# A change to a kernel

A Trainium2 kernel in raw Bass. Each change is traced through the code before it is run; then its result is given, and at the end why.

## The inputs

From the reference program:

~~~python
D_MODEL = 2048
BATCH = 1
SEQ = 256
DEPTH = 1
MIX_WIDTH = D_MODEL
ATTN_WIDTH = MIX_WIDTH // 2
LRU_WIDTH = MIX_WIDTH - ATTN_WIDTH
HEAD_DIM = 64
N_Q_HEADS = ATTN_WIDTH // HEAD_DIM
N_KV_HEADS = 4
Q_PER_KV = N_Q_HEADS // N_KV_HEADS
WINDOW = 128
BLOCK = 128
ROPE_THETA = 10000.0
LRU_BLOCK = 64
N_LRU_BLOCKS = LRU_WIDTH // LRU_BLOCK
CONV_WIDTH = 4
CONV_PAD_LEFT = 2
CONV_PAD_RIGHT = CONV_WIDTH - 1 - CONV_PAD_LEFT
LRU_C = 8.0
PEER_HEADS = 8
PEER_QDIM = 256
PEER_HALF = PEER_QDIM // 2
N_KEYS = 128
N_EXPERTS = N_KEYS * N_KEYS
PEER_TOPK = 16
PEER_CHUNK = 128
EPS = 1e-6
NEG = -1e30
Q_COLS = N_Q_HEADS * HEAD_DIM
KV_COLS = N_KV_HEADS * HEAD_DIM
IN_COLS = Q_COLS + 2 * KV_COLS + 2 * LRU_WIDTH
DEPTH_2 = 2
N_A_LAYERS = DEPTH_2 // 2
N_B_LAYERS = DEPTH_2 - N_A_LAYERS
SSD_EXPAND = 2
SSD_D_INNER = SSD_EXPAND * D_MODEL
SSD_HEAD_DIM = 64
SSD_N_HEADS = SSD_D_INNER // SSD_HEAD_DIM
SSD_N_GROUPS = 8
SSD_HEADS_PER_GROUP = SSD_N_HEADS // SSD_N_GROUPS
def setup_inputs(seed=0):
    out = dict(first_inputs(seed))
    for name, value in second_inputs(seed + 1).items():
        if name != "x":
            out[name + "_2"] = value
    return out
def setup_inputs(seed=0):
    import zlib
    import numpy as np
    out = dict(_drawn_inputs(seed))
    spreads = {}
    factors = {'sink': 8.0,
     'fwd_ba': 8.0,
     'fwd_bx': 8.0,
     'bwd_ba': 8.0,
     'bwd_bx': 8.0,
     'g_attn_out': 4.927,
     'g_lru_out': 5.356,
     'g_ffn': 8.0,
     'ada_b_2': 6.647,
     'ln_g_2': 3.938,
     'ln_b_2': 4.016,
     'a_conv_b_2': 8.0,
     'a_D_2': 8.0,
     'a_norm_g_2': 8.0}
    for name, (base, spread) in spreads.items():
        noise = np.random.default_rng([zlib.crc32(name.encode()), seed]).standard_normal(out[name].shape)
        drawn = base * np.exp(spread * noise) if base else spread * noise
        out[name] = __import__('jax').numpy.asarray(drawn.astype(out[name].dtype))
    for name, factor in factors.items():
        out[name] = (out[name] * factor).astype(out[name].dtype)
    return out
~~~

## The kernel

This version passes the check below. Parts that the changes do not touch are left out, as marked.

~~~python
from contextlib import ExitStack
import numpy as np
import concourse.bass as bass
from concourse import mybir
ALU = mybir.AluOpType
ACT = mybir.ActivationFunctionType
AX = mybir.AxisListType
F32 = mybir.dt.float32
F32R = mybir.dt.float32r
BF16 = mybir.dt.bfloat16
U32 = mybir.dt.uint32
ds = bass.ds
P = 128
S = 256
TT = S // P
D = 2048
KC = D // P
TILE = 1024
EPS = 1e-6
LN_EPS = 1e-5
ALPHA = 4.0 ** 0.25
NQ, HD, NKV = 16, 64, 4
QC = NQ * HD
KVC = 2 * NKV * HD
LRU = 1024
LC = LRU // P
PH = 8
NK = 128
TOPK = 16
QUARTERS = 4
EB = NK // QUARTERS
ADA = 512
DI = 4096
SG, SN, SHEADS = 8, 128, 64
XC = DI // P
BC = XC + 2 * SG
DG, DH = 3, 8
NEG = -1e30
class Columns:
    def __init__(self):
        self.at, self.n = {}, 0
    def add(self, name, width):
        self.at[name] = self.n
        self.n += width
    def __getitem__(self, name):
        return self.at[name]
PC = Columns()
# ... lines 48 to 55 left out
CC = Columns()
for _name, _w in [("ident", P), ("ones", P), ("iota", P), ("iota16", TOPK)]:
    CC.add(_name, _w)
CW = Columns()
for _name, _w in [("cos", TT * 32), ("sin", TT * 32), ("window", TT * S)]:
    CW.add(_name, _w)
CD = Columns()
for _name, _w in [("d0", DG * P), ("d1", DG * S), ("slopes", DG * DH)]:
    CD.add(_name, _w)
STREAM = [
# ... lines 66 to 70 left out
FIRST_BODY = {}
BODIES = 0
# ... lines 73 to 75 left out
NB = dict(STREAM)
class Chain:
    def __init__(self, eng, sem):
        self.eng, self.sem, self.n = eng, sem, 0
        self.offset = None
    def __call__(self, instruction):
        self.post(instruction)
        self.wait()
    def post(self, instruction):
        instruction.then_inc(self.sem, 1)
        self.n += 1
    def wait(self, back=0):
        n = self.n - back
        self.eng.wait_ge(self.sem, n if self.offset is None else self.offset + n)
    def loop(self, j, per):
        self.start, self.per = self.n, per
        self.offset = j * per
    def end(self, trips):
        assert self.n - self.start == self.per, (self.n - self.start, self.per)
        self.n = self.start + self.per * trips
        self.offset = None
def build(nc, a, out):
    ctx = ExitStack()
    with ctx:
        def psum(name, shape, dt=F32):
            return ctx.enter_context(nc.psum_tensor(name, shape, dt))
        def sb(name, shape, dt=F32, group=None):
            return (group or ctx).enter_context(nc.sbuf_tensor(name, shape, dt))
        names = {}
        def sem(name):
            if name not in names:
                names[name] = ctx.enter_context(nc.semaphore(name))
            return names[name]
        PS = psum("PS", [P, 8, 512])
        X = sb("X", [P, TT, D])
# ... lines 111 to 141 left out
        rtmp = sc
        sinkb = sb("sinkb", [P, NQ], F32, attn)
        sm = sb("sm", [P, 8, 2, 4], F32, attn)
        attn.close()
        lru = ExitStack()
        wbd = sb("wbd", [P, 4, LC, P], F32, lru)
        rr = sb("rr", [P, LC, S], F32, lru)
        ii = sb("ii", [P, LC, S], F32, lru)
        aa = sb("aa", [P, LC, S], F32, lru)
        hh = sb("hh", [P, 2, LC, S], F32, lru)
        spl = sb("spl", [P, 8, 2 * LC], F32, lru)
        rstdb = sb("rstdb", [P, 2, S], F32, lru)
        lru.close()
        mixer.close()
        peer = ExitStack()
        slotsT = sb("slotsT", [P, 3, S], F32, peer)
        hid0 = sb("hid0", [P, EB, S], F32, peer)
        route = ExitStack()
        pqT = sb("pqT", [P, 2 * PH, S], F32, route)
        score = sb("score", [P, TT * 2 * PH, NK], F32, route)
        topv = sb("topv", [P, TT * 2 * PH, TOPK], F32, route)
        topi = sb("topi", [P, TT * 2 * PH, TOPK], U32, route)
        topf = sb("topf", [P, TT * 2 * PH, TOPK], F32, route)
        cand = sb("cand", [P, TT * PH, TOPK, TOPK], F32, route)
        skT = cand[:, 0:PH, :, :].rearrange("p g x y -> p (g x y)").rearrange("p (i n) -> p i n", n=NK)
        pick = sb("pick", [P, TT * PH, TOPK], F32, route)
        seli = sb("seli", [P, TT * PH, TOPK], U32, route)
        selh = sb("selh", [P, 2, TT * PH, TOPK], U32, route)
        self_ = sb("self_", [P, 2, TT * PH, TOPK], F32, route)
        slots = sb("slots", [P, 3, TT * PH, TOPK], F32, route)
        rsum = sb("rsum", [P, TT * PH], F32, route)
        route.close()
        experts = ExitStack()
        hid1 = sb("hid1", [P, EB, S], F32, experts)
        hid = [hid0, hid1]
        hot1 = sb("hot1", [P, 2, 8, NK], F32, experts)
        hot2 = sb("hot2", [P, 2, 8, 2 * EB], F32, experts)
        ada = sb("ada", [P, 3, ADA], F32, experts)
        ada_acc = sb("ada_acc", [P, 2, 3, ADA], F32, experts)
        geluT = xtmp
        experts.close()
        final = ExitStack()
        row = sb("row", [P, D], F32, final)
        final.close()
        peer.close()
        ssd = ExitStack()
        xbc = sb("xbc", [P, BC, S], F32, ssd)
        cbuf = sb("cbuf", [P, 2, S], F32, ssd)
        w_dt = sb("w_dt", [P, KC, SHEADS], F32, ssd)
        causal = sb("causal", [P, P], F32, ssd)
        causal_b = sb("causal_b", [P, P], BF16, ssd)
        ident_b = sb("ident_b", [P, P], BF16, ssd)
        dts = sb("dts", [SHEADS, 8, S], F32, ssd)
        dtn = sb("dtn", [P, TT, SHEADS], F32, ssd)
# ... lines 196 to 210 left out
        Y = sb("Y", [P, TT, D], F32, norms)
# ... lines 212 to 232 left out
        ACT_BLOCKS = {"gate": 0, "w_pq": 8, "up0": 24, "up1": 56, "up2": 88, "up3": 120, "z": 152, "k2": 184, "q2": 208}
        DVE_BLOCKS = {"rec": 0, "xbc": 8}
        CHUNKS = {"w_out": 0, "down0": 16, "down1": 48, "down2": 80, "down3": 112, "a_out": 144, "b_out": 176}
# ... lines 236 to 238 left out
        def one(tensor, i):
            return tensor[:, ds(i, 1), :].rearrange("p a s -> p (a s)")
        def tile_source(name, j, u):
            if name in ("w_out", "a_out", "b_out"):
                return a[name][2 * j + u // 2][:, (u % 2) * TILE:(u % 2 + 1) * TILE]
            if name[:-1] in ("up", "down"):
                return a[("u" if name[:-1] == "up" else "v") + "_emb"][4 * j + (2 * EB * int(name[-1]) + u)]
            return a[name][4 * j + u]
# ... lines 247 to 251 left out
            def weight(name, j, u):
                first = name == STREAM[0][0] and type(j) is int
                if not first:
                    sp.wait_ge(lo_done, 4 * (j + FIRST_BODY[name]) + u - 3)
                sp.dma_start(raw[:, u, :], tile_source(name, j, u)).then_inc(raw_loaded[u], 16)
# ... lines 257 to 269 left out
        def _(pool):
# ... lines 271 to 276 left out
                for half in range(2):
                    pool.dma_start(wbd[64 * half:64 * half + 64, kind, :, 64 * half:64 * half + 64],
                                   a["gate_w"][kind, half]).then_inc(sem("bd_loaded"), 16)
            pool.wait_ge(sem("x1_done"), 1)
            pool.dma_start(skT, a["skT"]).then_inc(sem("keys_loaded"), 16)
            def low(body, u):
                pool.wait_ge(hi_done, 4 * body + u + 1)
                pool.tensor_tensor(w_lo[:, u, :], raw[:, u, :], w_hi[:, u, :].bitcast(F32), ALU.subtract)\
                    .then_inc(lo_done, 1)
            def lows(name):
                pool.wait_ge(lo_done, 4 * (FIRST_BODY[name] + 1))
                with pool.Fori(0, NB[name]) as j:
                    for u in range(4):
                        low(j + (FIRST_BODY[name] + 1), u)
            lows("up0")
            pool.wait_ge(sem("route_over"), 1)
            def slot_gates(n, n_before, width, r):
                o = hot2[:, r, :, 0:width]
                pool.wait_ge(sem("keys_matched"), n + (n_before + 1))
                pool.tensor_tensor(o, o, slotsT[:, 2, ds(8 * n, 8)].unsqueeze(2).to_broadcast([P, 8, width]), ALU.mult)\
                    .then_inc(sem("hot2_done"), 1)
            def ada_tiles(seg, k, buffer):
                for q in range(3):
                    pool.wait_ge(sem("ada_used"), 3 * k + (48 * seg + q + 1))
                    pool.dma_start(buffer[:, q, :], a["ada_w"][3 * k + (48 * seg + q)])\
                        .then_inc(sem(f"ada_loaded{q}"), 16)
            with pool.Fori(0, 16) as j:
                for r in range(2):
                    slot_gates(2 * j + r, 0, 2 * EB, r)
            for quarter in range(QUARTERS):
                if quarter:
                    with pool.Fori(0, 16) as k:
                        ada_tiles(2 * quarter - 1, k, ada)
                        if quarter < QUARTERS - 1:
                            for r in range(2):
                                slot_gates(2 * k + r, 32 * quarter, EB, r)
                with pool.Fori(0, 16) as k:
                    ada_tiles(2 * quarter, k, ada)
# ... lines 315 to 321 left out
            with pool.Fori(0, SG) as g:
                pool.wait_ge(sem("xs_turned"), g + 1)
                pool.tensor_copy(xs_st[:, :, :], xbc[:, ds(4 * g, 4), :]).then_inc(sem("xs_staged"), 1)
                pool.wait_ge(sem("cb_product"), g + 1)
                pool.tensor_copy(b_st[:, :], one(xbc, g + XC)).then_inc(sem("b_staged"), 1)
                pool.wait_ge(sem("group_done"), g + 1)
                pool.tensor_copy(pick_h[:, :, :], cc[0:SHEADS, ds(8 * g + CC["ident"], 8)].unsqueeze(2)
                                 .to_broadcast([SHEADS, 8, P])).then_inc(sem("heads_staged"), 1)
                for i in range(2):
                    ada_tiles(7, 2 * g + i, ada_z)
# ... lines 332 to 348 left out
        def _(pe):
            def three(o, w_h, w_l, x_h, x_l, start, stop):
                pe.matmul(o, w_h, x_h, start=start, stop=False, skip_group_check=True)
                pe.matmul(o, w_h, x_l, start=False, stop=False, skip_group_check=True)
                return pe.matmul(o, w_l, x_h, start=False, stop=stop, skip_group_check=True)
            def block_product(name, j, b, o):
                for h in range(2):
                    u = 2 * b + h
                    pe.wait_ge(lo_done, 4 * j + (4 * FIRST_BODY[name] + u + 1))
                    for k in range(8):
                        w = slice(k * P, k * P + P)
                        last = three(o, w_hi[:, u, w], w_lo[:, u, w], xt_hi[:, 8 * h + k, :], xt_lo[:, 8 * h + k, :],
                                     h == 0 and k == 0, h == 1 and k == 7)
                    last.then_inc(tile_used, 1)
            def channel_blocks(name, free, before):
                with pe.Fori(0, NB[name]) as j:
                    for b in range(2):
                        pe.wait_ge(free, 2 * j + before + b + 1)
                        block_product(name, j, b, PS[:, b, 0:S])
# ... lines 368 to 401 left out
            def all_rows(name):
                rows_body(name, 0, True, False)
                if NB[name] > 2:
                    with pe.Fori(1, NB[name] - 1) as j:
                        rows_body(name, j, False, False)
                rows_body(name, NB[name] - 1, False, True)
            def turn(n, by):
                for c in range(KC):
                    if c >= 8:
                        pe.wait_ge(xt_lo_done, KC * n + c - 7)
                    for tt in range(TT):
                        last = pe.matmul(PS[:, c % 8, tt * P:tt * P + P], X[:, tt, c * P:c * P + P], by(tt),
                                         start=True, stop=True)
                    last.then_inc(xt_turned, 1)
# ... lines 416 to 437 left out
            def scores(n):
                tt, g = steps[n]
                if n >= 2:
                    pe.wait_ge(sem("scores_read"), n - 1)
                for i in range(2):
                    for par in range(2):
                        h = slice(64 * par, 64 * par + 64)
                        last = pe.matmul(PS[:, 2 * (n % 2) + par, i * S:i * S + S],
                                         qT[h, 2 * g + i, tt * P:tt * P + P], kT[h, g, :], start=True, stop=True)
                last.then_inc(sem("scores_done"), 1)
# ... lines 448 to 495 left out
            pe.wait_ge(sem("keys_loaded"), 16)
            pe.wait_ge(act_free, 2 + ACT_BLOCKS["w_pq"] + 16)
            for tt in range(TT):
                for i in range(2 * PH):
                    last = pe.matmul(PS[:, 4 * tt + i // 4, (i % 4) * NK:(i % 4 + 1) * NK],
                                     pqT[:, i, tt * P:tt * P + P], skT[:, i, :], start=True, stop=True)
            last.then_inc(sem("keys_scored"), 1)
            pe.wait_ge(sem("scores_out"), 2)
            channel_blocks("up0", act_free, ACT_BLOCKS["up0"])
            pe.wait_ge(sem("slots_done"), 1)
            for what in range(3):
                for tt in range(TT):
                    last = pe.transpose(PS[:, 2 + what, tt * P:tt * P + P],
                                        slots[:, what, tt * PH:(tt + 1) * PH, :].rearrange("p h k -> p (h k)"), ident)
            last.then_inc(sem("slots_turned"), 1)
            pe.wait_ge(sem("route_over"), 1)
            pe.sem_inc(sem("gates_spread"), 2)
            def spread(n, n_before, width, r):
                pe.wait_ge(sem("hot1_done"), n + (n_before + 1))
                pe.wait_ge(sem("hot2_done"), n + (n_before + 1))
                pe.wait_ge(sem("gates_out"), n + (n_before + 1))
                for t in range(8):
                    last = pe.matmul(PS[:, 4 + r, t * width:(t + 1) * width], hot1[:, r, t, :], hot2[:, r, t, 0:width],
                                     start=True, stop=True, skip_group_check=True)
                last.then_inc(sem("gates_spread"), 1)
            with pe.Fori(0, 16) as j:
                for r in range(2):
                    pe.wait_ge(sem("gates_applied"), 2 * j + (r + 1))
                    spread(2 * j + r, 0, 2 * EB, r)
            for quarter in range(QUARTERS):
                up, down = f"up{quarter}", f"down{quarter}"
                if quarter:
                    with pe.Fori(0, 16) as j:
                        for b in range(2):
                            pe.wait_ge(act_free, 2 * j + (ACT_BLOCKS[up] + b + 1))
                            block_product(up, j, b, PS[:, b, 0:S])
                            if quarter < QUARTERS - 1:
                                spread(2 * j + b, 32 * quarter, EB, b)
                pe.wait_ge(sem("gates_applied"), 34)
                pe.wait_ge(sem("gates_out"), 2 + 32 * min(quarter + 1, 3))
                pe.wait_ge(act_free, 2 + ACT_BLOCKS[up] + EB)
                all_rows(down)
                pe.wait_ge(sem("x2_done"), quarter + 1)
# ... lines 539 to 570 left out
            with pe.Fori(0, SG) as g:
# ... lines 572 to 581 left out
                pe.matmul(PS[:, 2, S:S + P], b_st[:, P:S],
                          xbc[:, ds(g + XC + SG, 1), P:S].rearrange("p a s -> p (a s)"),
                          start=True, stop=True, skip_group_check=True).then_inc(sem("cb_product"), 1)
                def decays(k):
                    pe.wait_ge(sem("decays_read"), 8 * g + k + 1)
# ... lines 587 to 595 left out
                    pe.matmul(PS[:, o, S:S + P], ident_b[:, :], causal_b[:, :], start=False, stop=True,
                              skip_group_check=True).then_inc(sem("decays_spread"), 1)
                pe.wait_ge(sem("heads_staged"), g + 1)
                decays(0)
                for k in range(8):
# ... lines 601 to 625 left out
                    pe.matmul(PS[h, o, P:S], xd[:, 1, k * 64:k * 64 + 64], mm_[:, k % 2, S:S + P],
                              start=False, stop=True, skip_group_check=True).then_inc(sem("y_product"), 1)
            pe.wait_ge(sem("ada_used"), 48 * 8 + 3)
            for q in range(3):
# ... lines 630 to 642 left out
            def gate_rows(layer):
                for c in range(KC):
                    pe.wait_ge(sem("dcol_done"), KC * layer + c + 1)
                    pe.matmul(PS[:, c // 4, (c % 4) * P:(c % 4 + 1) * P], ones, dcol[:, c % 2, :],
                              start=True, stop=True, skip_group_check=True).then_inc(sem("gate_spread"), 1)
            pe.wait_ge(sem("y_copied"), 1)
            gate_rows(0)
# ... lines 650 to 702 left out
        def _(act):
            def high(body, u, first=False):
                act.wait_ge(raw_loaded[u], 16 * (body + 1))
                if not first:
                    act.wait_ge(tile_used, 4 * body + u - 3)
                act.activation(w_hi[:, u, :], raw[:, u, :], ACT.Copy).then_inc(hi_done, 1)
            def bodies(name, evac=None, start=0, n=None, last=False):
                n = NB[name] if n is None else n
                with act.Fori(start, start + n) as j:
                    for u in range(4):
                        if not last:
                            high(j + FIRST_BODY[name] + 1, u)
                        if evac and u % 2 == 1:
                            act.wait_ge(tile_used, 4 * (j + FIRST_BODY[name]) + u + 1)
                            evac(2 * j + u // 2, u // 2)
            def stage(name, source, k, s, body):
                act.wait_ge(tile_used, 4 * body + 2 * s + 2)
                act.activation(st_hi[:, s, :], source(k), ACT.Copy).then_inc(stage_hi_done, 1)
            def rows_bodies(name, source):
                f = FIRST_BODY[name]
                n = NB[name]
                act.wait_ge(tile_used, 4 * f)
                for s in range(2):
                    act.activation(st_hi[:, s, :], source(s), ACT.Copy).then_inc(stage_hi_done, 1)
                with act.Fori(0, n - 1) as j:
                    for u in range(4):
# ... lines 729 to 734 left out
            def turned(n, scale, bias=None):
                for c in range(KC):
                    act.wait_ge(xt_turned, KC * n + c + 1)
                    act.activation(xt_hi[:, c, :], PS[:, c % 8, 0:S], ACT.Identity, scale=scale(c),
                                   bias=bias(c) if bias else 0.0).then_inc(xt_hi_done, 1)
            def root(o, i, scale, eps):
                return act.activation(o, i, ACT.Sqrt, scale=scale, bias=pc[:, PC[eps]:PC[eps] + 1])
# ... lines 742 to 760 left out
            act.wait_ge(tile_used, 24)
            act.activation(kvn[:, :, :], PS[:, 4:6, :], ACT.Copy).then_inc(sem("qkv_out"), 1)
            bodies("gate", lambda i, b: act.activation(
                one(gateT, i), PS[:, b, 0:S],
# ... lines 765 to 767 left out
            act.activation(qT[:, :, :].rearrange("p c s -> p (c s)"), PS[:, 0:4, :].rearrange("p b n -> p (b n)"),
                           ACT.Copy).then_inc(sem("qkT_done"), 1)
            act.activation(kT[:, :, :].rearrange("p c s -> p (c s)"), PS[:, 4:6, :].rearrange("p b n -> p (b n)"),
                           ACT.Copy).then_inc(sem("qkT_done"), 1)
            for n in range(8):
                act.wait_ge(sem("max_done"), n + 1)
# ... lines 774 to 783 left out
                act.activation(pT[:, :, :].rearrange("p c s -> p (c s)"), PS[:, 4:6, :].rearrange("p b n -> p (b n)"),
                               ACT.Copy).then_inc(sem("pT_done"), 1)
            act.wait_ge(sem("attn_out"), 8)
            for tt in range(TT):
# ... lines 788 to 833 left out
            root(stat[:, 2:4], stat[:, 0:2], 1.0 / D, "eps").then_inc(sem("rms_root"), 1)
            turned(1, lambda c: pc[:, PC["g_ffn"] + c:PC["g_ffn"] + c + 1])
            bodies("w_pq", lambda i, b: act.activation(
                one(pqT, i), PS[:, b, 0:S], ACT.Copy).then_inc(act_free, 1))
            act.wait_ge(sem("keys_scored"), 1)
            for tt in range(TT):
                last = act.activation(score[:, tt * 16:(tt + 1) * 16, :].rearrange("p c s -> p (c s)"),
                                      PS[:, 4 * tt:4 * tt + 4, :].rearrange("p b n -> p (b n)"), ACT.Copy)
                last.then_inc(sem("scores_out"), 1)
            act.activation(silu_c[:, :], pc[:, PC["cond"]:PC["cond"] + KC], ACT.Silu).then_inc(sem("silu_c_done"), 1)
            bodies("up0", lambda i, b: act.activation(
                one(hid0, i), PS[:, b, 0:S], ACT.Gelu_apprx_tanh).then_inc(act_free, 1))
            act.wait_ge(sem("pick_shifted"), 1)
            act.activation(pick[:, :, :], pick[:, :, :], ACT.Exp).then_inc(sem("pick_exp"), 1)
            act.wait_ge(sem("slots_turned"), 1)
            act.activation(slotsT[:, :, :], PS[:, 2:5, 0:S], ACT.Copy).then_inc(sem("route_over"), 1)
            def gates_out(n, n_before, o, r, first):
                act.wait_ge(sem("gates_spread"), n + (n_before + 3))
                width = 2 * EB if first else EB
                src = PS[:, 4 + r, 0:8 * width].rearrange("p (t b) -> p b t", t=8)[:, width - EB:width, :]
                act.activation(o[:, :, ds(8 * n, 8)], src, ACT.Copy).then_inc(sem("gates_out"), 1)
            act.sem_inc(sem("gates_out"), 2)
            with act.Fori(0, 16) as j:
                for r in range(2):
                    gates_out(2 * j + r, 0, hid[1], r, True)
            for quarter in range(QUARTERS):
                up, down = f"up{quarter}", f"down{quarter}"
                if quarter:
                    with act.Fori(0, 16) as j:
                        for u in range(4):
                            high(j + (FIRST_BODY[up] + 1), u)
                            if u % 2 == 1:
                                b = u // 2
                                act.wait_ge(tile_used, 4 * j + (4 * FIRST_BODY[up] + u + 1))
                                act.wait_ge(sem("gated"), 2 * j + (EB * (quarter - 1) + b + 1))
                                act.activation(geluT[:, b, :], PS[:, b, 0:S], ACT.Gelu_apprx_tanh).then_inc(act_free, 1)
                                if quarter < QUARTERS - 1:
                                    gates_out(2 * j + b, 32 * quarter, hid[(quarter + 1) % 2], b, False)
                    act.wait_ge(sem("gated"), EB * quarter + 2)
                else:
                    act.wait_ge(sem("gates_applied"), 34)
                rows_bodies(down, lambda k: one(hid[quarter % 2], k))
            act.wait_ge(sem("x2_done"), QUARTERS)
# ... lines 877 to 888 left out
            with act.Fori(0, NB["xbc"]) as j:
                def silu(b):
                    i = 2 * j + b
                    act.wait_ge(sem("conv_done"), i + 1)
                    act.activation(one(xbc, i), cbuf[:, b, :], ACT.Silu,
                                   bias=pc[:, ds(i + PC["a_conv_b"], 1)]).then_inc(sem("conv_read"), 1)
                for u in range(4):
                    high(j + FIRST_BODY["xbc"] + 1, u)
                    if u >= 2:
                        silu(u - 2)
            act.activation(ident_b[:, :], ident, ACT.Copy)
            act.activation(causal_b[:, :], causal[:, :], ACT.Copy).then_inc(sem("masks_done"), 1)
            act.wait_ge(sem("dt_turned"), 1)
            act.activation(dtn[:, :, :].rearrange("p a s -> p (a s)"), PS[:, 3, 0:P], ACT.Copy)
# ... lines 903 to 910 left out
            with act.Fori(0, SG) as g:
                act.wait_ge(sem("cb_product"), g + 2)
                act.wait_ge(sem("mixed"), 8 * g + 2)
                act.activation(cbm[:, :], PS[:, 2, 0:384], ACT.Copy).then_inc(sem("cb_done"), 1)
                for k in range(8):
                    act.wait_ge(sem("decays_spread"), 8 * g + k + 1)
# ... lines 917 to 930 left out
            with act.Fori(0, SG) as g:
                act.activation(sq[:, :, :], xbc[:, ds(4 * g, 4), :], ACT.Square).then_inc(sem("group_squared"), 1)
                act.wait_ge(sem("group_summed"), g + 1)
                act.wait_ge(sem("ssd_normed"), g + 1)
# ... lines 935 to 955 left out
            bodies("k2", lambda i, b: act.activation(
                one(k2T, i), PS[:, b, 0:S], ACT.Copy).then_inc(act_free, 1))
            act.sem_inc(sem("v2_out"), 1)
            with act.Fori(0, DG) as g:
# ... lines 960 to 968 left out
            def queries(i, b):
                act.activation(one(q2T, i), PS[:, b, 0:S], ACT.Copy,
                               scale=float(P) ** -0.5).then_inc(act_free, 1)
# ... lines 972 to 977 left out
            with act.Fori(0, DH) as h:
# ... lines 979 to 983 left out
                act.activation(pT2[:, 0:8, :].rearrange("p c s -> p (c s)"),
                               PS[:, 3:5, :].rearrange("p b n -> p (b n)"), ACT.Copy)
                act.activation(pT2[:, 8, :], PS[:, 5, 0:P], ACT.Copy).then_inc(sem("pT2_done"), 1)
            act.wait_ge(sem("o_turned"), 1)
            act.activation(oT[:, 0:DH, :].rearrange("p c s -> p (c s)"), PS[:, 0:4, :].rearrange("p b n -> p (b n)"),
                           ACT.Copy).then_inc(sem("oT_done"), 1)
            act.wait_ge(sem("oT_done"), 1)
            rows_bodies("b_out", lambda k: one(oT, k))
            layer_norm(1)
        @block.vector
        def _(dve):
            link = Chain(dve, dve_link)
            def low(body, u):
                dve.wait_ge(hi_done, 4 * body + u + 1)
                dve.tensor_tensor(w_lo[:, u, :], raw[:, u, :], w_hi[:, u, :].bitcast(F32), ALU.subtract)\
                    .then_inc(lo_done, 1)
            def bodies(name, evac=None):
                with dve.Fori(0, NB[name]) as j:
                    if evac:
                        link.loop(j, evac.links * 2)
                    for u in range(4):
                        low(j + FIRST_BODY[name] + 1, u)
                        if evac and u % 2 == 1:
                            dve.wait_ge(tile_used, 4 * j + (4 * FIRST_BODY[name] + u + 1))
                            evac(2 * j + u // 2, u // 2)
                if evac:
                    link.end(NB[name])
            def stage(source, k, s, name):
                dve.wait_ge(stage_hi_done, k + (CHUNKS[name] + 1))
                dve.tensor_tensor(st_lo[:, s, :], source(k), st_hi[:, s, :].bitcast(F32), ALU.subtract)\
                    .then_inc(stage_lo_done, 1)
            def rows_bodies(name, source):
                for s in range(2):
                    stage(source, s, s, name)
                with dve.Fori(0, NB[name] - 1) as j:
                    for u in range(4):
                        low(j + (FIRST_BODY[name] + 1), u)
                        if u % 2 == 1:
                            stage(source, 2 * j + (2 + u // 2), u // 2, name)
                if name != "b_out":
                    for u in range(4):
                        low(FIRST_BODY[name] + NB[name], u)
                dve.wait_ge(tile_used, 4 * (FIRST_BODY[name] + NB[name]))
            def banks(first, n):
                return PS[:, first:first + n, :].rearrange("p b n -> p (b n)")
            def turned(n, scale, bias=None):
                for c in range(KC):
                    src = PS[:, c % 8, 0:S]
                    hi = xt_hi[:, c, :].bitcast(F32)
                    dve.wait_ge(xt_hi_done, KC * n + c + 1)
                    if bias:
                        link(dve.tensor_scalar(xtmp[:, c % 2, :], src, scale(c), bias(c), ALU.mult, ALU.add))
                        o = dve.tensor_tensor(xt_lo[:, c, :], xtmp[:, c % 2, :], hi, ALU.subtract)
                    else:
                        o = dve.scalar_tensor_tensor(xt_lo[:, c, :], src, scale(c), hi, ALU.mult, ALU.subtract)
                    o.then_inc(xt_lo_done, 1)
            def row_norms(n):
                dve.wait_ge(sem("rms_root"), n)
                link(dve.reciprocal(stat[:, 12:14], stat[:, 2:4]))
                for tt in range(TT):
                    last = dve.tensor_scalar(diag[:, tt, :], ident, stat[:, 12 + tt:13 + tt], None, ALU.mult)
                last.then_inc(sem("diag_done"), 1)
            def softplus(o, x, e, t1, t2, t3):
                link(dve.tensor_scalar(t1, e, 2.0, None, ALU.add))
                link(dve.reciprocal(t1, t1))
                link(dve.tensor_tensor(t1, t1, e, ALU.mult))
                link(dve.tensor_tensor(t2, t1, t1, ALU.mult))
                link(dve.tensor_scalar(t3, t2, 1.0 / 17, None, ALU.mult))
                for n in range(15, 1, -2):
                    link(dve.scalar_tensor_tensor(t3, t3, 1.0 / n, t2, ALU.add, ALU.mult))
                link(dve.scalar_tensor_tensor(t3, t3, 1.0, t1, ALU.add, ALU.mult))
                link(dve.tensor_scalar(t1, x, 0.0, None, ALU.max))
                link(dve.scalar_tensor_tensor(o, t3, 2.0, t1, ALU.mult, ALU.add))
            def convolve(o, src, weight, centre):
                link(dve.tensor_scalar(o, src, weight(centre), None, ALU.mult))
                for t in range(4):
                    d = t - centre
                    if d < 0:
                        link(dve.scalar_tensor_tensor(o[:, -d:S], src[:, 0:S + d], weight(t), o[:, -d:S], ALU.mult, ALU.add))
                    if d > 0:
                        link(dve.scalar_tensor_tensor(o[:, 0:S - d], src[:, d:S], weight(t), o[:, 0:S - d], ALU.mult, ALU.add))
# ... lines 1065 to 1073 left out
            def recurrent(i, b):
                convolve(one(convT, i), PS[:, b, 0:S], lambda t: pc[:, ds(4 * i + (PC["conv_w"] + t), 1)], 2)
                link(dve.tensor_scalar(one(convT, i), one(convT, i), pc[:, ds(i + PC["conv_b"], 1)], None, ALU.add))
                dve.sem_inc(dve_free, 1)
# ... lines 1078 to 1082 left out
            for tt in range(TT):
                def angles(name, shape):
                    return cw[:, CW[name] + tt * 32:CW[name] + tt * 32 + 32].unsqueeze(1).to_broadcast(shape)
                for src, heads, outs in (
# ... lines 1087 to 1116 left out
            for n, (tt, g) in enumerate(steps):
# ... lines 1118 to 1124 left out
                dve.tensor_tensor(o, PS[:, 6, 0:S].rearrange("p (r i d) -> p r i d", r=2, i=2),
                                  sm[:, n, 1, :].rearrange("p (r i) -> p r i", r=2).unsqueeze(3)
                                  .to_broadcast([P, 2, 2, HD]), ALU.mult).then_inc(sem("attn_out"), 1)
            row_norms(2)
            dve.wait_ge(sem("y_attn_done"), 1)
# ... lines 1130 to 1162 left out
            def add_product(signal):
                for tt in range(TT):
                    last = dve.tensor_tensor(X[:, tt, :], X[:, tt, :], banks(4 * tt, 4), ALU.add)
                    if tt == 0:
                        link.post(last)
                last.then_inc(signal, 1)
# ... lines 1169 to 1193 left out
            G = TT * PH
            for tt in range(TT):
                g = slice(tt * PH, (tt + 1) * PH)
                link.post(dve.tensor_tensor(cand[:, g, :, :],
                                            v[:, g, 0, :].unsqueeze(3).to_broadcast([P, PH, TOPK, TOPK]),
                                            v[:, g, 1, :].unsqueeze(2).to_broadcast([P, PH, TOPK, TOPK]), ALU.add))
            link(dve.tensor_copy(topf[:, :, :], topi[:, :, :]))
            left = score[:, :, :].rearrange("p c s -> p (c s)").rearrange("p (i n) -> p i n", n=TOPK * TOPK)
# ... lines 1202 to 1206 left out
            link(dve.tensor_tensor(selh[:, 0, :, :].bitcast(F32), pick[:, :, :],
                                   pick[:, :, 0:1].to_broadcast([P, G, TOPK]), ALU.subtract))
            dve.tensor_copy(pick[:, :, :], selh[:, 0, :, :].bitcast(F32)).then_inc(sem("pick_shifted"), 1)
            f = topf[:, :, :].rearrange("p (g h) k -> p g h k", h=2)
            match = pqT[:, :, :].rearrange("p c s -> p (c s)").rearrange("p (i x y) -> p i x y", x=TOPK, y=TOPK)
            sixteen = cc[:, CC["iota16"]:CC["iota16"] + TOPK]
            for h in range(2):
                link(dve.tensor_tensor(match, sixteen.unsqueeze(1).unsqueeze(1).to_broadcast([P, G, TOPK, TOPK]),
                                       self_[:, h, :, :].unsqueeze(3).to_broadcast([P, G, TOPK, TOPK]), ALU.is_equal))
                link(dve.tensor_tensor(match, match, f[:, :, h, :].unsqueeze(2).to_broadcast([P, G, TOPK, TOPK]), ALU.mult))
                link(dve.tensor_reduce(slots[:, h, :, :], match, AX.X, ALU.add))
            dve.wait_ge(sem("pick_exp"), 1)
            link(dve.tensor_reduce(rsum[:, :], pick[:, :, :], AX.X, ALU.add))
            link(dve.reciprocal(rsum[:, :], rsum[:, :]))
            dve.tensor_tensor(slots[:, 2, :, :], pick[:, :, :], rsum[:, :].unsqueeze(2).to_broadcast([P, G, TOPK]),
                              ALU.mult).then_inc(sem("slots_done"), 1)
            dve.wait_ge(sem("silu_c_done"), 1)
            dve.wait_ge(sem("route_over"), 1)
            dve.sem_inc(sem("ada_used"), 3)
            dve.sem_inc(sem("gates_applied"), 2)
            dve.sem_inc(sem("gated"), 2)
            def key_rows(n, n_before, base, width, r):
                dve.wait_ge(sem("gates_spread"), n + (n_before + 1))
                def match(o, first, w, row):
                    keys = cc[:, CC["iota"] + first:CC["iota"] + first + w].unsqueeze(1).to_broadcast([P, 8, w])
                    return dve.tensor_tensor(o, keys, slotsT[:, row, ds(8 * n, 8)].unsqueeze(2).to_broadcast([P, 8, w]),
                                             ALU.is_equal)
                match(hot2[:, r, :, 0:width], base, width, 1).then_inc(sem("keys_matched"), 1)
                match(hot1[:, r, :, :], 0, NK, 0).then_inc(sem("hot1_done"), 1)
            def ada_product(seg, k, q, buffer, acc):
                dve.wait_ge(sem(f"ada_loaded{q}"), 16 * k + 16 * (16 * seg + 1))
                dve.wait_ge(sem("ada_used"), 3 * k + (48 * seg + q + 1))
                dve.scalar_tensor_tensor(acc[:, q, :], buffer[:, q, :], silu_c[:, ds(k, 1)], acc[:, q, :],
                                         ALU.mult, ALU.add).then_inc(sem("ada_used"), 1)
            with dve.Fori(0, 16) as j:
                for r in range(2):
                    key_rows(2 * j + r, 0, 0, 2 * EB, r)
                for r in range(2):
                    n = 2 * j + r
                    dve.wait_ge(sem("gates_out"), n + 3)
                    x = hid0[:, :, ds(8 * n, 8)]
                    dve.tensor_tensor(x, x, PS[:, 4 + r, :].rearrange("p (t b) -> p b t", t=8)[:, 0:EB, :], ALU.mult)\
                        .then_inc(sem("gates_applied"), 1)
            dve.wait_ge(sem("gates_applied"), 34)
            dve.wait_ge(lo_done, 4 * (FIRST_BODY["down0"] + 1))
            for quarter in range(QUARTERS):
                up, down = f"up{quarter}", f"down{quarter}"
                if quarter:
                    link(dve.memset(ada_acc[:, 1, :, :], 0.0))
                    with dve.Fori(0, 16) as j:
                        for u in range(4):
                            b = u // 2
                            if u % 2 == 0 and quarter < QUARTERS - 1:
                                key_rows(2 * j + b, 32 * quarter, (quarter + 1) * EB, EB, b)
                            low(j + (FIRST_BODY[up] + 1), u)
                            if u % 2 == 1:
                                i = 2 * j + b
                                dve.wait_ge(act_free, i + (2 + ACT_BLOCKS[up] + 1))
                                x = one(hid[quarter % 2], i)
                                dve.tensor_tensor(x, x, geluT[:, b, :], ALU.mult).then_inc(sem("gated"), 1)
                            if u:
                                ada_product(2 * quarter - 1, j, u - 1, ada, ada_acc[:, 1, :, :])
                    dve.wait_ge(sem("gated"), EB * quarter + 2)
                link(dve.memset(ada_acc[:, 0, :, :], 0.0))
                source = lambda k: one(hid[quarter % 2], k)
# ... lines 1272 to 1343 left out
                def add(k):
                    c = 4 * g + k // 2
                    dve.wait_ge(sem("y_product"), 8 * g + (k + 4))
                    dve.scalar_tensor_tensor(one(xbc, c), one(xbc, c), pc[:, ds(c + PC["skip"], 1)],
                                             PS[:, 5 + (k // 2) % 2, 0:S], ALU.mult, ALU.add)\
                        .then_inc(sem("y_added"), 1)
                    dve.wait_ge(act_free, c + (2 + ACT_BLOCKS["z"] + 1))
                    dve.wait_ge(sem("y_added"), c + 3)
                    dve.tensor_tensor(one(xbc, c), one(xbc, c), zt[:, (k // 2) % 2, :], ALU.mult)\
                        .then_inc(sem("y_gated"), 1)
# ... lines 1354 to 1461 left out
def lay_out(i):
    f = np.float32
    c = np.ascontiguousarray
    def columns(v):
        return v.reshape(-1, P).T
    def blocks(w):
        n = w.shape[1] // P
        return c(w.reshape(2, 8, P, n, P).transpose(3, 0, 2, 1, 4)).reshape(2 * n, P, TILE)
# ... lines 1470 to 1489 left out
    W = DG * DH * P
# ... lines 1491 to 1505 left out
    def put(name, v):
        pc[:v.shape[0], PC[name]:PC[name] + v.shape[1]] = v
# ... lines 1508 to 1554 left out
def kernel(**inputs):
    import concourse.bacc as bacc
    from concourse.bass_utils import run_bass_kernel_spmd
    arrays = lay_out({k: np.asarray(v) for k, v in inputs.items()})
    nc = bacc.Bacc("TRN2", target_bir_lowering=False, num_devices=1)
    aps = {k: nc.dram_tensor(f"in_{k}", v.shape, F32, kind="ExternalInput").ap() for k, v in arrays.items()}
    out = nc.dram_tensor("out", (P, TT, D), F32, kind="ExternalOutput").ap()
    build(nc, aps, out)
    got = run_bass_kernel_spmd(nc, [{f"in_{k}": v for k, v in arrays.items()}], core_ids=[0])
    y = got.results[0]["out"]
    return np.ascontiguousarray(y.transpose(1, 0, 2)).reshape(1, S, D)
~~~

## The check

Each version is built for the chip and then run in the instruction-level simulator with its race detector on. The run must end, and the outputs must be finite and agree with the reference within bounds. A version can fail by a data race, a semaphore race, a deadlock, NaN or inf, wrong values, a read of memory that it has not written, or a refusal by the build. The simulator fills memory that was never written with NaN and refuses most reads of bytes that still belong to an earlier tile.

## Change 1, to the kernel above

~~~diff
--- before.py
+++ after.py
@@ -154,7 +154,8 @@
         lru.close()
         mixer.close()
         peer = ExitStack()
-        slotsT = sb("slotsT", [P, 3, S], F32, peer)
+        slotsT = sb("slotsT", [P, 2, S], F32, peer)
+        slot_gate = sb("slot_gate", [P, 2, S], F32R, peer)
         hid0 = sb("hid0", [P, EB, S], F32, peer)
         route = ExitStack()
         pqT = sb("pqT", [P, 2 * PH, S], F32, route)
@@ -174,8 +175,9 @@
         experts = ExitStack()
         hid1 = sb("hid1", [P, EB, S], F32, experts)
         hid = [hid0, hid1]
-        hot1 = sb("hot1", [P, 2, 8, NK], F32, experts)
+        hot1 = sb("hot1", [P, 2, 8, NK], F32R, experts)
         hot2 = sb("hot2", [P, 2, 8, 2 * EB], F32, experts)
+        hot2_gate = sb("hot2_gate", [P, 2, 2, 8, 2 * EB], F32R, experts)
         ada = sb("ada", [P, 3, ADA], F32, experts)
         ada_acc = sb("ada_acc", [P, 2, 3, ADA], F32, experts)
         geluT = xtmp
@@ -289,12 +291,14 @@
                     for u in range(4):
                         low(j + (FIRST_BODY[name] + 1), u)
             lows("up0")
-            pool.wait_ge(sem("route_over"), 1)
+            pool.wait_ge(sem("route_over"), 2)
             def slot_gates(n, n_before, width, r):
-                o = hot2[:, r, :, 0:width]
+                shape = [P, 2, 8, width]
                 pool.wait_ge(sem("keys_matched"), n + (n_before + 1))
-                pool.tensor_tensor(o, o, slotsT[:, 2, ds(8 * n, 8)].unsqueeze(2).to_broadcast([P, 8, width]), ALU.mult)\
-                    .then_inc(sem("hot2_done"), 1)
+                pool.tensor_tensor(hot2_gate[:, r, :, :, 0:width],
+                                   hot2[:, r, :, 0:width].unsqueeze(1).to_broadcast(shape),
+                                   slot_gate[:, :, ds(8 * n, 8)].bitcast(F32).unsqueeze(3).to_broadcast(shape),
+                                   ALU.mult).then_inc(sem("hot2_done"), 1)
             def ada_tiles(seg, k, buffer):
                 for q in range(3):
                     pool.wait_ge(sem("ada_used"), 3 * k + (48 * seg + q + 1))
@@ -508,15 +512,17 @@
                     last = pe.transpose(PS[:, 2 + what, tt * P:tt * P + P],
                                         slots[:, what, tt * PH:(tt + 1) * PH, :].rearrange("p h k -> p (h k)"), ident)
             last.then_inc(sem("slots_turned"), 1)
-            pe.wait_ge(sem("route_over"), 1)
+            pe.wait_ge(sem("route_over"), 2)
             pe.sem_inc(sem("gates_spread"), 2)
             def spread(n, n_before, width, r):
                 pe.wait_ge(sem("hot1_done"), n + (n_before + 1))
                 pe.wait_ge(sem("hot2_done"), n + (n_before + 1))
                 pe.wait_ge(sem("gates_out"), n + (n_before + 1))
                 for t in range(8):
-                    last = pe.matmul(PS[:, 4 + r, t * width:(t + 1) * width], hot1[:, r, t, :], hot2[:, r, t, 0:width],
-                                     start=True, stop=True, skip_group_check=True)
+                    for part in range(2):
+                        last = pe.matmul(PS[:, 4 + r, t * width:(t + 1) * width], hot1[:, r, t, :],
+                                         hot2_gate[:, r, part, t, 0:width], start=part == 0, stop=part == 1,
+                                         skip_group_check=True)
                 last.then_inc(sem("gates_spread"), 1)
             with pe.Fori(0, 16) as j:
                 for r in range(2):
@@ -846,7 +852,8 @@
             act.wait_ge(sem("pick_shifted"), 1)
             act.activation(pick[:, :, :], pick[:, :, :], ACT.Exp).then_inc(sem("pick_exp"), 1)
             act.wait_ge(sem("slots_turned"), 1)
-            act.activation(slotsT[:, :, :], PS[:, 2:5, 0:S], ACT.Copy).then_inc(sem("route_over"), 1)
+            act.activation(slot_gate[:, 0, :], PS[:, 4, 0:S], ACT.Copy).then_inc(sem("slot_gate_high"), 1)
+            act.activation(slotsT[:, :, :], PS[:, 2:4, 0:S], ACT.Copy).then_inc(sem("route_over"), 1)
             def gates_out(n, n_before, o, r, first):
                 act.wait_ge(sem("gates_spread"), n + (n_before + 3))
                 width = 2 * EB if first else EB
@@ -1221,7 +1228,10 @@
             dve.tensor_tensor(slots[:, 2, :, :], pick[:, :, :], rsum[:, :].unsqueeze(2).to_broadcast([P, G, TOPK]),
                               ALU.mult).then_inc(sem("slots_done"), 1)
             dve.wait_ge(sem("silu_c_done"), 1)
-            dve.wait_ge(sem("route_over"), 1)
+            dve.wait_ge(sem("slot_gate_high"), 1)
+            dve.tensor_tensor(slot_gate[:, 1, :], PS[:, 4, 0:S], slot_gate[:, 0, :].bitcast(F32), ALU.subtract)\
+                .then_inc(sem("route_over"), 1)
+            dve.wait_ge(sem("route_over"), 2)
             dve.sem_inc(sem("ada_used"), 3)
             dve.sem_inc(sem("gates_applied"), 2)
             dve.sem_inc(sem("gated"), 2)
@@ -1238,15 +1248,19 @@
                 dve.wait_ge(sem("ada_used"), 3 * k + (48 * seg + q + 1))
                 dve.scalar_tensor_tensor(acc[:, q, :], buffer[:, q, :], silu_c[:, ds(k, 1)], acc[:, q, :],
                                          ALU.mult, ALU.add).then_inc(sem("ada_used"), 1)
-            with dve.Fori(0, 16) as j:
+            def gates_onto_first(n, r):
+                dve.wait_ge(sem("gates_out"), n + 3)
+                x = hid0[:, :, ds(8 * n, 8)]
+                dve.tensor_tensor(x, x, PS[:, 4 + r, :].rearrange("p (t b) -> p b t", t=8)[:, 0:EB, :], ALU.mult)\
+                    .then_inc(sem("gates_applied"), 1)
+            for r in range(2):
+                key_rows(r, 0, 0, 2 * EB, r)
+            with dve.Fori(0, 15) as j:
                 for r in range(2):
-                    key_rows(2 * j + r, 0, 0, 2 * EB, r)
-                for r in range(2):
-                    n = 2 * j + r
-                    dve.wait_ge(sem("gates_out"), n + 3)
-                    x = hid0[:, :, ds(8 * n, 8)]
-                    dve.tensor_tensor(x, x, PS[:, 4 + r, :].rearrange("p (t b) -> p b t", t=8)[:, 0:EB, :], ALU.mult)\
-                        .then_inc(sem("gates_applied"), 1)
+                    key_rows(2 * j + (2 + r), 0, 0, 2 * EB, r)
+                    gates_onto_first(2 * j + r, r)
+            for r in range(2):
+                gates_onto_first(30 + r, r)
             dve.wait_ge(sem("gates_applied"), 34)
             dve.wait_ge(lo_done, 4 * (FIRST_BODY["down0"] + 1))
             for quarter in range(QUARTERS):
~~~

### Trace

1. The hunks in diff order.
 - Allocation: `slotsT` shrinks to `[P, 2, S]`, and `slot_gate` `[P, 2, S]` F32R is new in `peer`.
 - Experts: `hot1` becomes F32R, and `hot2_gate` `[P, 2, 2, 8, 2 * EB]` F32R is new.
 - Pool: waits `route_over` 2. `slot_gates` reads `hot2` and `slot_gate` and writes `hot2_gate`.
 - PE: waits `route_over` 2. `spread` issues two matmuls per `t` into bank 4 + r.
 - ACT: bank 4 goes to `slot_gate[:, 0]` (`slot_gate_high`), banks 2 and 3 go to `slotsT` (`route_over`).
 - DVE: bank 4 minus high goes to `slot_gate[:, 1]` (`route_over`), then a wait for 2.
 - DVE loop: `key_rows` runs two steps ahead of `gates_onto_first`.

2. Who writes the slot data? PE transposes `what` 0, 1, 2 into banks 2, 3, 4. ACT waits `slots_turned`, then copies bank 4 to `slot_gate[:, 0, :]`. DVE waits `slot_gate_high` 1 before reading bank 4 and the high half. Meanwhile ACT reads banks 2 and 3 only, so ACT and DVE are never on one bank together. Shapes are [P, 256] against [P, 256], and [P, 2, 256] against `PS[:, 2:4, 0:S]`. DVE has a single PSUM input, which is legal.

3. Can `route_over` be met by the wrong increment? ACT and DVE add one each, and all three printed waiters ask for 2, which needs both. DVE's added subtraction follows `silu_c_done`. ACT reaches `slot_gate_high` after `slots_turned`, which needs `slots_done`, issued earlier on DVE. No cycle forms.

4. DVE rotation by hand. PE, ACT and DVE seed `gates_spread`, `gates_out` and `gates_applied` with 2 each.
 - `key_rows(0)` and `key_rows(1)` wait `gates_spread` 1 and 2: met.
 - j=0, r=0: `key_rows(2)` waits 3, so `spread(0)` must finish. It needs `hot1_done` 1, `hot2_done` 1, `gates_out` 1 and `gates_applied` 1, all available. Then `gates_onto_first(0)` waits `gates_out` 3, which ACT gives after `gates_spread` 3.
 - j=7, r=0: `key_rows(16)` waits `gates_spread` 17, which is `spread(14)`. That needs `gates_applied` 15, reached by apply 12, issued earlier.
 - j=14, r=1: `key_rows(31)` and apply 29. The tail applies 30 and 31, and the total is 34.
 The deadlock question closes on these counts.

5. Are `hot1`, `hot2` or `hot2_gate` overwritten early? `key_rows(n)` waits for `spread(n-2)`, which itself waited for `hot2_done` n-1. Hence Pool has read `hot2[:, r]` and PE has read `hot1[:, r]`. Pool's write of `hot2_gate[:, r]` waits `keys_matched` n+1, which comes after that same `gates_spread` wait. In later quarters `key_rows` keeps the same wait with `n_before` 32 and 64. Each slot is protected.

6. Does the second start clear the first sum? For t=0, part 0 has start=True and part 1 accumulates; t=1 part 0 then clears the bits of the bank. The Trainium skill's PSUM page says such a clear removes bits and not data, and t=0 is complete by then. For t=1 part 1, the bits of its own columns were just set. Widths: 8 × 64 = 512 columns fills exactly one bank, 8 × 32 = 256 half of one. `spread(n)` waits both `gates_out` and, in the first loop, `gates_applied`, before rewriting the bank.

7. Are the values right? `hot1` holds 0 or 1. The high half times 0 or 1 stays a value already rounded to F32R, and the low half carries the remainder, as `w_hi` and `w_lo` do. The sum restores the gate closely. Writers of F32R operands are declared F32R, and Pool reads SBUF only. `.bitcast(F32)` on `slot_gate` gives a plain F32 input; the broadcasts agree on [P, 2, 8, width].

8. Does the memory still fit? Growth is 1 KiB in `peer` and 8 KiB in `experts`, so the sum is needed. Experts, bytes per partition: `hid1` 32768, `hot1` 8192, `hot2` 4096, `hot2_gate` 2·2·8·64·4 = 8192, `ada` 6144, `ada_acc` 12288: 71680. Around it in `peer`: `slotsT` 2048, `slot_gate` 2048, `hid0` 32768. Together 108544.

9. The route group, which shares the space of experts, is 3 × 16384 (`pqT`, `score`, `cand`) + 3 × 2048 (`topv`, `topi`, `topf`) + 2 × 1024 (`pick`, `seli`) + 2 × 2048 (`selh`, `self_`) + 3072 + 64 = 64576. Before the change experts was 63488, so route set the peak of `peer`: 3072 + 32768 + 64576 = 100416. Now experts sets it at 108544, a peak rise of 8128.

10. What is permanently live beside it? Several declarations are left out, but uses fix a minimum size.
 - `X` 2·2048·4 = 16384.
 - `raw`, `w_hi`, `w_lo` are indexed u = 0..3 with TILE 1024: 3 × 16384 = 49152. `w_hi` is bitcast to F32, and `w_lo` is multiplied beside F32R operands, so 4 bytes are taken.
 - `xt_hi`, `xt_lo` with 16 chunks of 256: 32768.
 - `st_hi`, `st_lo` with two slots of 256: 4096.
 - `xtmp`, which is also `geluT`: 2048.
 - `cc` has 128·3 + 16 = 400 columns: 1600.
 Sum 106048. All of these serve the up and down quarters while the experts buffers exist.

11. Total of the named part: 106048 + 108544 = 214592. The Trainium skill's SBUF page gives 224 KiB active less 16 KiB of descriptor scratch, about 208 KiB or 212992. The sum is 1600 above that, before `pc`, `stat`, `diag` and `silu_c`. `pc` alone holds at least `a_conv_b` 48, `skip` 32, `conv_w` 32, `g_ffn` 16 and `cond` 16 columns: 576 bytes. `diag` of two 128-column tiles adds 1024.

12. Is the bound consistent with the version that passes? 106048 + 100416 = 206464, leaving 6528 for `pc`, `diag` and the rest, which is plausible. The rise of 8128 is larger than that whole remainder. Even if `xtmp` shared bytes with the stage buffers, 212544 + 576 + 1024 would exceed 212992. The conclusion survives that doubt; only an unseen alias among the large buffers could undo it.

13. Weighing: ordering, PSUM use and arithmetic all close. The one fault met is allocation: `experts` grows past what SBUF leaves, and this comes at build time on every schedule. The remaining doubt is the undeclared sizes of the base buffers. The forecast is that the build runs out of SBUF space while allocating the experts group.

Verdict before the run: the build refuses it (chance of passing: 13 in 100).

### Result

The version was refused by the build.

~~~text
AssertionError: ran out of SBUF while allocating tensor ada_acc (dt.float32[128, 2, 3, 512]); need 12288B, have 6752B (base=222592, top=229344)
  line 1576, in kernel: build(nc, aps, out)
  line 182, in build: ada_acc = sb("ada_acc", [P, 2, 3, ADA], F32, experts)
  line 103, in sb: return (group or ctx).enter_context(nc.sbuf_tensor(name, shape, dt))
~~~

## Trying a fix

Steps 8 to 13 found this fault. `ada_acc` needs 12288 bytes and 6752 remain between base 222592 and top 229344: 5536 short. One-step buffers free 6144, 4096 from `hot2_gate` and 2048 from `hot2`, but their writers must then wait for the previous step's reader.

~~~diff
--- before.py
+++ after.py
@@ -177,6 +177,6 @@
         hid = [hid0, hid1]
         hot1 = sb("hot1", [P, 2, 8, NK], F32R, experts)
-        hot2 = sb("hot2", [P, 2, 8, 2 * EB], F32, experts)
-        hot2_gate = sb("hot2_gate", [P, 2, 2, 8, 2 * EB], F32R, experts)
+        hot2 = sb("hot2", [P, 8, 2 * EB], F32, experts)
+        hot2_gate = sb("hot2_gate", [P, 2, 8, 2 * EB], F32R, experts)
         ada = sb("ada", [P, 3, ADA], F32, experts)
         ada_acc = sb("ada_acc", [P, 2, 3, ADA], F32, experts)
@@ -296,6 +296,7 @@
                 shape = [P, 2, 8, width]
                 pool.wait_ge(sem("keys_matched"), n + (n_before + 1))
-                pool.tensor_tensor(hot2_gate[:, r, :, :, 0:width],
-                                   hot2[:, r, :, 0:width].unsqueeze(1).to_broadcast(shape),
+                pool.wait_ge(sem("gates_spread"), n + (n_before + 2))
+                pool.tensor_tensor(hot2_gate[:, :, :, 0:width],
+                                   hot2[:, :, 0:width].unsqueeze(1).to_broadcast(shape),
                                    slot_gate[:, :, ds(8 * n, 8)].bitcast(F32).unsqueeze(3).to_broadcast(shape),
                                    ALU.mult).then_inc(sem("hot2_done"), 1)
@@ -522,5 +523,5 @@
                     for part in range(2):
                         last = pe.matmul(PS[:, 4 + r, t * width:(t + 1) * width], hot1[:, r, t, :],
-                                         hot2_gate[:, r, part, t, 0:width], start=part == 0, stop=part == 1,
+                                         hot2_gate[:, part, t, 0:width], start=part == 0, stop=part == 1,
                                          skip_group_check=True)
                 last.then_inc(sem("gates_spread"), 1)
@@ -1238,9 +1239,10 @@
             def key_rows(n, n_before, base, width, r):
                 dve.wait_ge(sem("gates_spread"), n + (n_before + 1))
+                dve.wait_ge(sem("hot2_done"), n + n_before)
                 def match(o, first, w, row):
                     keys = cc[:, CC["iota"] + first:CC["iota"] + first + w].unsqueeze(1).to_broadcast([P, 8, w])
                     return dve.tensor_tensor(o, keys, slotsT[:, row, ds(8 * n, 8)].unsqueeze(2).to_broadcast([P, 8, w]),
                                              ALU.is_equal)
-                match(hot2[:, r, :, 0:width], base, width, 1).then_inc(sem("keys_matched"), 1)
+                match(hot2[:, :, 0:width], base, width, 1).then_inc(sem("keys_matched"), 1)
                 match(hot1[:, r, :, :], 0, NK, 0).then_inc(sem("hot1_done"), 1)
             def ada_product(seg, k, q, buffer, acc):
~~~

The room becomes 12896 bytes against 12288, leaving 608. Pool's write n waits for `spread(n-1)`, whose first-loop need is apply n-3, issued before `key_rows(n)`. DVE's new wait needs Pool step n-1, which waits only for `spread(n-2)`, already required there. Later quarters load their `ada` tiles before the slot gates, so no cycle forms. The risks are the zero wait at step 0 and a fault the build stop hid. Chance of passing: 84 in 100.

The patched version passed the check.

The pass confirms that the smaller buffers fit and that the added waits close without a race or deadlock in the check; the patched version was not run on a chip. It cures the fault. It gives up the overlap of Pool's step with the previous `spread`, and of DVE's `hot2` match with Pool's previous step. One forecast phrase is too narrow: "waits only for `spread(n-2)`" omits `keys_matched` and, in later quarters, `ada_used`. That no cycle forms in later quarters also rests on left-out lines, since part of DVE's work in each quarter is not printed; there the pass is the evidence.

## Why change 1 failed

The rule is that the tensors live together must end at or below the top that the allocator may use; it comes from the message. Before the change `route` was larger than `experts`, and from the same start of `peer` it left 2592 B spare. The rise of 8128 B in the peak of `peer` passes that spare by exactly the shortfall.

On a chip. The build refuses this version, so no program exists and nothing reaches a chip.

The trace in hindsight. Steps 8 to 12 decided it, with `hot2_gate` as the growth. The recount gives 71680 B for experts, 108544 B with the rest of `peer`, 64576 B for route and a rise of 8128 B, as written.

Steps 10 to 12 rested on buffers whose declarations are left out, taken at the smallest size their uses allow. The message puts the start of `peer` at 126336 against the 106048 named; the 20288 B between them is not itemised.

Step 11 measured against 212992, while the message prints top=229344. The message does not show whether the 16 KiB scratch lies below the base, but 16384 + 3904 = 20288 would fit that.

The refusal left the ordering findings of steps 2 to 7 untested. The patched version ran the rotation, the split gate and the paired matmuls and passed, which supports steps 2 to 4, 6 and 7.

To carry over. When a change adds or widens an SBUF buffer in a group that shares space with another, sum both groups in bytes before and after, and compare the larger with what the permanent buffers leave. The group that set the peak before need not set it afterwards.
